# A change to a kernel

A Trainium2 kernel in raw Bass. Each change is traced through the code before it is run; then its result is given, and at the end why.

## The inputs

From the reference program:

~~~python
D_MODEL = 1024
BATCH = 1
SEQ = 256
DEPTH = 2
N_EVEN = (DEPTH + 1) // 2
N_ODD = DEPTH // 2
D_FF = 2816
NORM_EPS = 1e-6
ATTN_HEADS = 8
HEAD_DIM = 64
ATTN_WIDTH = ATTN_HEADS * HEAD_DIM
ROT_DIM = HEAD_DIM // 4
ROPE_THETA = 500000.0
MOBA_BLOCK = 256
MOBA_TOPK = 3
MOBA_Q_CHUNK = 32
LRU_WIDTH = 512
LRU_HEADS = 8
LRU_HEAD_DIM = LRU_WIDTH // LRU_HEADS
LRU_CONV = 4
LRU_C = 8.0
AB_IN = 3 * ATTN_WIDTH + 2 * LRU_WIDTH
AB_OUT = ATTN_WIDTH + LRU_WIDTH
SC_WIDTH = D_MODEL
SC_CONV = 3
DEPTH_2 = 1
GRID_W = 64
CTX_LEN = 256
MIX_WIDTH = D_MODEL
FOURIER_HEAD_DIM = 64
FOURIER_WIDTH = MIX_WIDTH // 4
FOURIER_HEADS = FOURIER_WIDTH // FOURIER_HEAD_DIM
SSD_WIDTH = MIX_WIDTH - FOURIER_WIDTH
SSD_HEAD_DIM = 64
SSD_HEADS = SSD_WIDTH // SSD_HEAD_DIM
SSD_GROUPS = 4
SSD_STATE = 128
GROUP_STATE = SSD_GROUPS * SSD_STATE
CONV_WIDTH = 3
CHUNK = 128
N_MOD = 9
MACARON_WEIGHT = 0.5
EPS = 1e-6
CONV_DIM = GROUP_STATE + SSD_WIDTH + GROUP_STATE
_drawn_inputs = setup_inputs
def setup_inputs(seed=0):
    out = dict(first_inputs(seed))
    for name, value in second_inputs(seed + 1).items():
        if name != "x":
            out[name + "_2"] = value
    return out
def setup_inputs(seed=0):
    import zlib
    import numpy as np
    out = dict(_drawn_inputs(seed))
    spreads = {}
    factors = {'lru_gate_a_b': 27.893,
     'lru_gate_x_b': 8.0,
     'ctx_2': 35.912,
     'ada_b_2': 3.429,
     'ffn1_norm_pre_2': 2.83,
     'ffn1_norm_post_2': 3.506,
     'conv_b_2': 8.0,
     'd_skip_2': 30.123,
     'ffn2_norm_pre_2': 3.141,
     'ffn2_norm_post_2': 3.976,
     'c_ctx_2': 4.283}
    for name, (base, spread) in spreads.items():
        noise = np.random.default_rng([zlib.crc32(name.encode()), seed]).standard_normal(out[name].shape)
        drawn = base * np.exp(spread * noise) if base else spread * noise
        out[name] = jnp.asarray(drawn.astype(out[name].dtype))
    for name, factor in factors.items():
        out[name] = (out[name] * factor).astype(out[name].dtype)
    return out
~~~

## The kernel

This version passes the check below. Parts that the changes do not touch are left out, as marked.

~~~python
from contextlib import ExitStack
import numpy as np
import concourse.bass as bass
from concourse import mybir
F32 = mybir.dt.float32
F32R = mybir.dt.float32r
ACT = mybir.ActivationFunctionType
ALU = mybir.AluOpType
AX = mybir.AxisListType
P = 128
D = 1024
KT = D // P
TOK = 256
TT = TOK // P
FF = 2816
FS = 256
STEPS = FF // FS
HEADS, HD = 8, 64
HALF_ROT = HD // 8
LRU_W = 512
LT = LRU_W // P
# ... lines 22 to 24 left out
SSD_H, SSD_P = 12, 64
SSD_W = SSD_H * SSD_P
SSD_G = 4
GW = SSD_W // SSD_G
HPG = SSD_H // SSD_G
FOURIER = 256
XBC_T = (512 + SSD_W + 512) // P
CM_T, XS_T, BM_T = 0, 4, 10
NDT = 2 * SSD_H
# ... lines 34 to 47 left out
BASE, NSLOT = {}, 0
# ... lines 49 to 94 left out
XBC_PAIRS = [[(XS_T + 2 * p, XS_T + 2 * p + 1) for p in range(5)],
             [(XS_T + 2 * p, XS_T + 2 * p + 1) for p in range(3)] + [(CM_T + g, BM_T + g) for g in range(SSD_G)]]
XBC_BANKS = [[4, 5, 0, 1, 2], [0, 1, 2, 3, 0, 7, 0]]
XBC_BEFORE = [0, len(XBC_PAIRS[0])]
ROWS = 32 + SSD_H
MIX_AB, MIX_SC, MIX_SSD = 4, 4, 5
MIX0 = {"ab": 0, "sc": MIX_AB, "ssd": MIX_AB + MIX_SC}
def build(nc, weights, ada_w, x_in, ctx_in, pre_rows, post_rows, small, mod, out):
    with ExitStack() as stack:
        def sb(name, shape, dt=F32):
            return stack.enter_context(nc.sbuf_tensor(name, shape, dt))
        def sem(name):
            return stack.enter_context(nc.semaphore(name))
# ... lines 108 to 112 left out
        actT_hi = sb("actT_hi", [P, 2, TOK], F32R)
        actT_lo = sb("actT_lo", [P, 2, TOK], F32R)
        silu = sb("silu", [P, TT, FS])
        act_tok = sb("act_tok", [P, TT, FS])
        x = sb("x", [P, TT, D])
        xn = sb("xn", [P, TT, D])
# ... lines 119 to 124 left out
        rstd = sb("rstd", [P, 4])
        neg_half = sb("neg_half", [P, 8])
        state0 = sb("state0", [P, 2, SSD_G, GW])
        arena = sb("arena", [P, 13580])
        ident = sb("ident", [P, P])
        lru_cols = sb("lru_cols", [P, LT, 8])
# ... lines 131 to 137 stand in the diff
        dt = sb("dt", [P, TT, NDT])
        dta = sb("dta", [P, TT, 2, ROWS])
        neg_a = sb("neg_a", [P, NDT])
        pcol = sb("pcol", [P, TT + 1, NDT])
        exp_p = sb("exp_p", [P, TT, NDT])
        gstat = sb("gstat", [P, 3, TT * SSD_G])
# ... lines 144 to 146 left out
        tp = stack.enter_context(nc.psum_tensor("tp", [P, TT, 512], F32))
        def part(at, *shape):
            n = int(np.prod(shape))
            v = arena[:, at:at + n]
            if len(shape) == 2:
                v = v.rearrange("p (a b) -> p a b", a=shape[0])
            elif len(shape) == 3:
                v = v.rearrange("p (a b c) -> p a b c", a=shape[0], b=shape[1])
            return v
# ... lines 156 to 167 left out
        decay = part(6156, LT, TOK)
# ... lines 169 to 180 left out
        cgate = part(0, 2, TOK)
        cx = part(12828, 2, TOK + SC_CONV - 1)
        conv_y = [part(3612, KT // 2, TOK), part(11804, KT // 2, TOK)]
        xbc_of = [part(at, XBC_T, TOK) for at in (3612, 0)]
        bm_tok = part(1536, TT, 512)
# ... lines 186 to 201 stand in the diff
        f_out = junk[:, 0, :].rearrange("p (f l) -> p f l", f=2)
        cb_far = silu
# ... lines 204 to 209 stand in the diff
        landed = [sem(f"landed_{r}") for r in range(RAW)]
        hi_ready, lo_ready, slot_used = sem("hi_ready"), sem("lo_ready"), sem("slot_used")
        consts, late_consts, c_loaded, ctx_loaded, stored = sem("consts"), sem("late_consts"), sem("c_loaded"), sem("ctx_loaded"), sem("stored")
        x_loaded = [sem(f"x_loaded_{t}") for t in range(TT)]
        row_pre, row_post, pre_mod, post_mod = sem("row_pre"), sem("row_post"), sem("pre_mod"), sem("post_mod")
        halves, ssd_consts, dn_scaled, x_scaled = sem("halves"), sem("ssd_consts"), sem("dn_scaled"), sem("x_scaled")
        bias_loaded, row_first = sem("bias_loaded"), sem("row_first")
        ssq_ready, rstd_ready, x_new, xn_ready = sem("ssq_ready"), sem("rstd_ready"), sem("x_new"), sem("xn_ready")
        hT_psum, hT_hi_ready, hT_lo_ready = sem("hT_psum"), sem("hT_hi_ready"), sem("hT_lo_ready")
        first_tok = sem("first_tok")
        silu_ready, act_ready = sem("silu_ready"), sem("act_ready")
        actT_psum, actT_hi_ready, actT_lo_ready = sem("actT_psum"), sem("actT_hi_ready"), sem("actT_lo_ready")
        dve_step, pool_step = sem("dve_step"), sem("pool_step")
        c_ready = sem("c_ready")
        ada_landed = [sem(f"ada_landed_{q}") for q in range(ADA_RING)]
        ada_used, mod_turned, mod_biased, ada_stored = sem("ada_used"), sem("mod_turned"), sem("mod_biased"), sem("ada_stored")
        mixT_psum, mix_hi, mix_lo = sem("mixT_psum"), sem("mix_hi"), sem("mix_lo")
        ab_evac, xc_ready, gates_done, gates_ready = sem("ab_evac"), sem("xc_ready"), sem("gates_done"), sem("gates_ready")
        lam_z, lam_exp, lru_c_ready = sem("lam_z"), sem("lam_exp"), sem("lru_c_ready")
        lru_tanh, lru_decay, lru_ratio, lru_root, rec_ready = sem("lru_tanh"), sem("lru_decay"), sem("lru_ratio"), sem("lru_root"), sem("rec_ready")
        roped, qkT_psum, qkT_hi, qkT_lo = sem("roped"), sem("qkT_psum"), sem("qkT_hi"), sem("qkT_lo")
        scores_done, masked_ready, exp_ready = sem("scores_done"), sem("masked_ready"), sem("exp_ready")
        expT_psum, expT_ready, attn_psum, attn_ready = sem("expT_psum"), sem("expT_ready"), sem("attn_psum"), sem("attn_ready")
        sc_gate, sc_mixed = sem("sc_gate"), sem("sc_mixed")
        dt_wide, dt_turned = sem("dt_wide"), sem("dt_turned")
        dt_z, dt_exp, dta_ready, a_exp = sem("dt_z"), sem("dt_exp"), sem("dta_ready"), sem("a_exp")
        p_psum, p_ready, p_arg, p_exp = sem("p_psum"), sem("p_ready"), sem("p_arg"), sem("p_exp")
        xbc_evac, conv_done, xbc_ready = sem("xbc_evac"), sem("conv_done"), sem("xbc_ready")
# ... lines 238 to 248 stand in the diff
                      "tri": tri, "gate_bd": gate_bd}
        ALL_LATE = 16 * (len(late_tiles) + 1)
        def stream_of(s):
            return ctx_x if s in CTX else x
# ... lines 253 to 275 left out
        def rows_bank(r):
            return (tp, gu)[r % 2][:, :, :]
        def tok_bank(t):
            return (gu, tp)[t][:, :, :].rearrange("p a b -> p (a b)")[:, 0:SSD_W]
        def y_at(t, a, b):
            at = 512 + t * SSD_W
            return x_cols[:, at + a:at + b]
        def by_head(v):
            return v.rearrange("p (h d) -> p h d", d=SSD_P)
# ... lines 285 to 291 left out
        def _(sp):
# ... lines 293 to 308 left out
            for s, name in enumerate(SUB):
                for n in range(BASE[name], LAST[s]):
                    load(n + RAW)
                    at = n - BASE[name] - 4
# ... lines 313 to 326 left out
        def _(pe):
# ... lines 328 to 489 left out
            def ab(s, n0):
# ... lines 491 to 536 left out
                def weighted(h):
                    pe.wait_ge(expT_ready, h + 1)
                    if h == 0:
                        pe.wait_ge(ab_evac, 8)
                    eT, v = expT[h], slice(h * HD, (h + 1) * HD)
                    pe.matmul(dn[:, 1, v], eT[:, 0:P], vtok[:, 0, v], start=True, stop=True)
                    pe.matmul(dn[:, 1, 512 + h * HD:512 + (h + 1) * HD], eT[:, P:2 * P], vtok[:, 0, v],
                              start=True, stop=False)
                    m = pe.matmul(dn[:, 1, 512 + h * HD:512 + (h + 1) * HD], eT[:, 2 * P:3 * P], vtok[:, 1, v],
                                  start=False, stop=True)
                    if h == HEADS - 1:
                        m.then_inc(attn_psum, 1)
# ... lines 549 to 655 left out
            def ctx_mix(s, n0):
# ... lines 657 to 666 left out
                pe.wait_ge(conv_done, 2)
                transposed(s + 1, 1)
                log_decays(0)
                pe.wait_ge(conv_done, 5)
# ... lines 671 to 674 left out
                m.then_inc(tokT_psum, 1)
            def context_b_tokens():
                pe.wait_ge(xbc_ready, 5)
                pe.wait_ge(p_ready, 1)
# ... lines 679 to 683 left out
                m.then_inc(tokT_psum, 1)
            def context_states():
                pe.wait_ge(tok_ready, 2 * TT)
                pe.wait_ge(xdt_ready, 2)
# ... lines 688 to 693 left out
            def ssd(s, n0):
                xbc = xbc_of[1]
                def xbc_slot(p, q):
                    col_slot(n0 + 9 + 2 * p + q, xbc_bank(1, p)[:, q * TOK:(q + 1) * TOK])
                def fourier_tokens():
# ... lines 699 to 705 left out
                    m.then_inc(four_psum, 1)
                def fourier_channels():
# ... lines 708 to 712 left out
                    m.then_inc(four_psum, 1)
                def fourier_mixed():
# ... lines 715 to 718 left out
                    m.then_inc(four_psum, 1)
                def differences(r):
                    if r == 0:
                        pe.wait_ge(row_split, 1)
                        pe.wait_ge(p_ready, 2)
# ... lines 724 to 758 stand in the diff
                    m.then_inc(cb_psum, 1)
                def far(g):
                    pe.wait_ge(cb_far_ready, g + 1)
                    if g:
                        pe.wait_ge(yoff_used, TT * g)
                    else:
                        pe.wait_ge(state1_ready, 2)
                        pe.wait_ge(far_ready, 2)
                    c = slice(g * GW, (g + 1) * GW)
                    for t in range(TT):
                        for d in range(2):
                            o, cm = gu[:, t, d * GW:(d + 1) * GW], xbc[:, CM_T + g, t * P:(t + 1) * P]
                            if t == d:
                                m = pe.matmul(o, cm, state0[:, d, g, :], start=True, stop=True)
                            else:
                                pe.matmul(o, cm, state1[d][:, c], start=True, stop=False)
# ... lines 775 to 798 stand in the diff
                dt_tokens(1)
                fourier_tokens()
                xbc_slot(0, 1)
                fourier_channels()
                xbc_slot(1, 0)
                log_decays(1)
                fourier_mixed()
                xbc_slot(1, 1)
                differences(0)
                xbc_slot(2, 0)
                differences(1)
# ... lines 810 to 851 stand in the diff
                    pe.wait_ge(y_ready, t + 1)
                    for i in range(SSD_W // P):
                        o = tp[:, t, i * P:(i + 1) * P] if i < 4 else gu[:, t, (i - 4) * P:(i - 3) * P]
                        m = pe.transpose(o, y_sum[:, t, i * P:(i + 1) * P], ident[:])
# ... lines 856 to 866 left out
        def _(act):
            def copy(o, i, done, **kw):
                act.activation(o, i, ACT.Copy, **kw).then_inc(done, 1)
# ... lines 870 to 876 left out
            def after_slots(n, count):
                for q in range(count):
                    upper(n + q + RING)
# ... lines 880 to 1005 left out
            def ab(s, n0):
# ... lines 1007 to 1017 left out
                def gates(pair):
                    act.wait_ge(gates_done, pair + 1)
                    for g, o in enumerate((rgate, igate)):
                        for j in range(2):
                            i = 2 * pair + j
                            act.activation(o[:, i, :], lru_bank(g)[:, j, :], ACT.Sigmoid,
                                           bias=lru_cols[:, i, 5 + g:6 + g]).then_inc(gates_ready, 1)
                def exponential(h):
# ... lines 1026 to 1028 left out
                    act.activation(expo[h % 4][:, 0:P], masked[h % 4][:, 0:P], ACT.Exp,
                                   bias=soft[:, 1, h, 0:1], accum_out=soft[:, 2, h, 0:1])
                    act.activation(expo[h % 4][:, P:3 * P], masked[h % 4][:, P:3 * P], ACT.Exp,
                                   bias=soft[:, 1, h, 1:2], accum_out=soft[:, 2, h, 1:2]).then_inc(exp_ready, 1)
# ... lines 1033 to 1121 left out
            def dt_exponential(turn):
                act.wait_ge(dt_z, turn + 1)
                act.activation(dt_tmp[:, 1, :], dt_tmp[:, 1, :], ACT.Exp).then_inc(dt_exp, 1)
            def centre(turn, p, n):
                act.wait_ge(slot_used, n + 2)
                for q, i in enumerate(XBC_PAIRS[turn][p]):
                    m = act.activation(xbc_of[turn][:, i, :], xbc_bank(turn, p)[:, q * TOK:(q + 1) * TOK], ACT.Copy,
                                       scale=ssd_cols[:, i, 1:2])
                m.then_inc(xbc_evac, 1)
            def convolved(turn, p):
                act.wait_ge(conv_done, XBC_BEFORE[turn] + p + 1)
# ... lines 1133 to 1135 left out
            def ctx_mix(s, n0):
                act.activation(neg_a[:], ssd_rows[:, NDT:2 * NDT], ACT.Exp).then_inc(a_exp, 1)
# ... lines 1138 to 1154 left out
                act.wait_ge(tokT_psum, 1)
# ... lines 1156 to 1159 left out
                act.activation(exp_p[:, :, :], exp_p[:, :, :], ACT.Exp).then_inc(p_exp, 1)
            def context_b_tokens():
                act.wait_ge(tokT_psum, 2)
# ... lines 1163 to 1168 left out
            def ssd(s, n0):
                def taken(group, t):
                    if group == 0:
                        act.activation(u_tok[:, t, :], gu[:, 0, 0:FOURIER], ACT.Copy)
                        act.activation(z_tok[:, t, 0:256], gu[:, 0, FOURIER:512], ACT.Silu).then_inc(wide_ready, 1)
                    else:
# ... lines 1175 to 1183 stand in the diff
                xbc0 = n0 + 9
                opening(s, n0, taken, lambda t: None)
                dt_turning(1, n0 + 8)
                after_slots(n0 + 8, 1)
                act.wait_ge(four_psum, 1)
# ... lines 1189 to 1194 stand in the diff
                after_slots(xbc0 + 1, 1)
                act.wait_ge(p_psum, 2)
                copy(logs, log_bank(1), p_ready)
                copy(log_rows, tp[0:ROWS, 1, :], row_split_hi)
# ... lines 1199 to 1228 stand in the diff
                convolved(1, 5)
                after_slots(xbc0 + 10, 2)
                centre(1, 6, xbc0 + 12)
                cb_taken(2)
# ... lines 1233 to 1235 left out
                for t in range(TT):
                    act.wait_ge(y_gated, t + 1)
# ... lines 1238 to 1250 left out
            act.dma_start(ident[:], small["ident"]).then_inc(consts, 16)
# ... lines 1252 to 1262 left out
        def _(dve):
            steps = [0]
            def then(ins):
                steps[0] += 1
                ins.then_inc(dve_step, 1)
                dve.wait_ge(dve_step, steps[0])
            def rest(n):
# ... lines 1270 to 1273 left out
                dve.tensor_tensor(w_lo[:, r, :], raw[:, n % RAW, :], w_hi[:, r, :].bitcast(F32),
                                  ALU.subtract).then_inc(lo_ready, 1)
            def after_slots(n, count):
                for q in range(count):
                    rest(n + q + RING)
            def lower(o, i, hi, done):
                dve.tensor_tensor(o, i, hi.bitcast(F32), ALU.subtract).then_inc(done, 1)
            def out_scaled(s, t):
# ... lines 1282 to 1285 left out
                for half in range(2):
                    c = half_of(half)
                    dve.wait_ge(ssq_ready, 2 * (NORM_N["post", s, t] - 1) + half + 1)
                    dve.tensor_tensor(xn[:, t, c], dn[:, t, c], post_row[:, c], ALU.mult).then_inc(dn_scaled, 1)
            def added(s, t, parts=1):
                dve.wait_ge(dn_scaled, 2 * (X_NEW_N[s] - TT + t + 1))
                dve.wait_ge(rstd_ready, NORM_N["post", s, t])
                for q in range(parts):
                    c = slice(q * D // parts, (q + 1) * D // parts)
                    xt = stream_of(s)[:, t, c]
                    dve.scalar_tensor_tensor(xt, xn[:, t, c], rstd[:, 2 + t:3 + t], xt, ALU.mult, ALU.add).then_inc(x_new, 1)
            def in_scaled(s, t):
# ... lines 1298 to 1300 left out
                dve.tensor_tensor(xn[:, t, :], stream_of(s)[:, t, :], pre_row[:], ALU.mult).then_inc(x_scaled, 1)
            def normalised(s, t):
# ... lines 1303 to 1309 left out
                dve.scalar_tensor_tensor(xn[:, t, :], i, rstd[:, t:t + 1], row[:], ALU.mult,
                                         ALU.add if s in MOD else ALU.mult).then_inc(xn_ready, 1)
# ... lines 1312 to 1363 left out
            def log1p(tiles):
                u, s1, s2, acc = tiles
# ... lines 1366 to 1466 left out
            def ab(s, n0):
# ... lines 1468 to 1507 left out
                def weighted(t):
                    dve.tensor_tensor(attn[:, t, :].rearrange("p (h d) -> p h d", h=HEADS),
                                      dn[:, 1, t * 512:(t + 1) * 512].rearrange("p (h d) -> p h d", h=HEADS),
                                      soft[:, 3, :, t].unsqueeze(2).broadcast_to([P, HEADS, HD]), ALU.mult).then_inc(attn_ready, 1)
# ... lines 1512 to 1601 left out
            def dt_parts():
                z, u, s1, s2, acc, mz = (dt_tmp[:, q, :] for q in range(6))
                return z, u, s1, s2, acc, mz, lambda v: v.rearrange("p (t h) -> p t h", t=TT)
            def dt_biased(turn):
                z, u, s1, s2, acc, mz, both = dt_parts()
                dve.wait_ge(dt_turned, turn + 1)
# ... lines 1608 to 1612 left out
            def dt_softplus(turn):
                z, u, s1, s2, acc, mz, both = dt_parts()
# ... lines 1615 to 1621 left out
                dve.tensor_tensor(dta[:, :, :, 0:SSD_H], by_way, rate, ALU.mult).then_inc(dta_ready, 1)
            def tapped(turn, p):
                dve.wait_ge(xbc_evac, XBC_BEFORE[turn] + p + 1)
                for j, o, v in ((0, slice(1, TOK), slice(0, TOK - 1)), (2, slice(0, TOK - 1), slice(1, TOK))):
                    for q, i in enumerate(XBC_PAIRS[turn][p]):
                        y = xbc_of[turn][:, i, o]
                        src = xbc_bank(turn, p)[:, q * TOK + v.start:q * TOK + v.stop]
                        m = dve.scalar_tensor_tensor(y, src, ssd_cols[:, i, j:j + 1], y, ALU.mult, ALU.add)
                    if j == 0:
                        then(m)
                    else:
                        m.then_inc(conv_done, 1)
            def x_times(w):
                for d in range(2):
# ... lines 1636 to 1638 left out
                    m.then_inc(xdt_ready, 1)
            def ctx_mix(s, n0):
# ... lines 1641 to 1655 left out
                            normalised(SC, t)
                dve.wait_ge(p_ready, 1)
                dve.tensor_tensor(exp_p[:, :, :], pcol[:, 2, :].unsqueeze(1).broadcast_to([P, TT, NDT]),
                                  pcol[:, 0:2, :], ALU.subtract).then_inc(p_arg, 1)
# ... lines 1660 to 1669 stand in the diff
                    lower(log_rows[c], tp[c, 1, :], log_rows[c], row_split)
                def far_logs():
                    ends = [logs[:, 2 * NDT + d * SSD_H:2 * NDT + (d + 1) * SSD_H] for d in range(2)]
                    own = logs.rearrange("p (a b) -> p a b", a=2)[:, :, 0:SSD_H]
                    dve.wait_ge(p_ready, 2)
                    dve.tensor_scalar(exps[:, 3 * NDT:4 * NDT], logs[:, 2 * NDT:3 * NDT], 1.0, None, ALU.mult)
                    dve.tensor_tensor(exps[:, 2 * NDT:3 * NDT].rearrange("p (d h) -> p d h", d=2),
                                      logs[:, 2 * NDT:3 * NDT].rearrange("p (d h) -> p d h", d=2), own, ALU.subtract)
# ... lines 1678 to 1717 stand in the diff
                after_slots(xbc0 + 2, 2)
# ... lines 1719 to 1748 stand in the diff
                        c, r = slice(g * GW, (g + 1) * GW), t * SSD_G + g
                        m = dve.scalar_tensor_tensor(y_sum[:, t, c], y_sum[:, t, c], gstat[:, 2, r:r + 1], ssd_norm[:, c],
                                                     ALU.mult, ALU.mult)
                    m.then_inc(y_ready, 1)
                for t in range(TT):
                    c = slice(t * P, (t + 1) * P)
                    dve.wait_ge(mix_hi, MIX0["ssd"] + 2 + 2 * t)
                    lower(hT_lo[:, 2:6, c], tp[:, t, :].rearrange("p (k c) -> p k c", k=4), hT_hi[:, 2:6, c], mix_lo)
                    dve.wait_ge(mix_hi, MIX0["ssd"] + 3 + 2 * t)
# ... lines 1758 to 1772 left out
        def _(pool):
            steps = [0]
            def then(ins):
                steps[0] += 1
                ins.then_inc(pool_step, 1)
                pool.wait_ge(pool_step, steps[0])
            def inverse_root(kind, s, t):
# ... lines 1780 to 1782 left out
                pool.tensor_scalar(ms[:, c], ssq[:, c, 0], eps, None, ALU.add).then_inc(pool_step, 1)
# ... lines 1784 to 1804 left out
            def rows_in(s):
                rows_load(s)
                rows_scaled(s)
            def later_states():
# ... lines 1809 to 1821 stand in the diff
                    v, _, _, gate = MOD[s]
                    pool.dma_start(by_tile(mod_row), mod_vector(v, gate)).then_inc(row_post, 16)
                    if SUB[s] == "ssd":
                        later_states()
# ... lines 1826 to 1836 left out
            for s, name in enumerate(SUB):
                if s in EARLY and s - 1 in WITH_POST:
                    pool.wait_ge(x_new, X_NEW_N[s - 1])
                pool.wait_ge(xn_ready, TT * (s + 1))
                if s == 0:
                    pool.wait_ge(lo_ready, RING)
                    for v in range(2):
# ... lines 1844 to 1854 stand in the diff
                    for tile_name, tile in late_tiles.items():
                        pool.dma_start(tile if tile_name in ("gate_bd", "causal") else tile[:], small[tile_name]).then_inc(late_consts, 16)
                    pool.dma_start(ssd_rows[:], small["ssd_rows"][0, :].partition_broadcast(P)).then_inc(late_consts, 16)
                    pool.wait_ge(late_consts, ALL_LATE)
                    rows_in(1)
                if s == SOURCE[CTX[0] - 1] + 1:
                    pool.dma_start(ctx_x, ctx_in.rearrange("(t p) d -> p t d", p=P)).then_inc(ctx_loaded, 16)
                    pool.dma_start(ada_bias, small["ada_b"]).then_inc(bias_loaded, 16)
                if name == "ffn_4":
                    pool.wait_ge(slot_used, BASE[name] + 30)
                    for tile_name, tile in (("dft_l", dft_l), ("dft_d", dft_d), ("fourier_bd", fourier_bd)):
                        pool.dma_start(tile, small[tile_name]).then_inc(ssd_consts, 16)
                    pool.dma_start(ssd_norm, small["ssd_norm"][0, :].partition_broadcast(P)).then_inc(ssd_consts, 16)
                if s == FFNS[1]:
                    ada_store(0)
# ... lines 1870 to 1876 stand in the diff
                    if s + 1 in EARLY:
                        pre_roots(s + 1)
                    if s in FFNS[2:4]:
                        ada_store(FFNS.index(s) - 1)
                        pool.wait_ge(ada_stored, 16 * FFNS.index(s))
                if name == "ssd":
                    for t in range(TT):
# ... lines 1884 to 1886 left out
                        pool.tensor_tensor(gstat[:, 2, c], gstat[:, 1, c], neg_half[:, 0:SSD_G], ALU.pow).then_inc(gr_ready, 1)
# ... lines 1888 to 1912 left out
def kernel(x, ffn1_w_gate, ffn1_w_up, ffn1_w_down, ffn2_w_gate, ffn2_w_up, ffn2_w_down, norm_pre,
# ... lines 1914 to 1946 left out
    def pairs(w):
        bd = np.zeros((P, len(w) // 2, P), np.float32)
        for h in range(len(w)):
            at = slice(HD * (h % 2), HD * (h % 2) + HD)
# ... lines 1951 to 1959 left out
    diag = np.where(i[None, :] <= i[:, None], 0.0, -1e30)
# ... lines 1961 to 1963 left out
    small_arrays = {
# ... lines 1965 to 1967 left out
        "rope": np.stack([np.cos(angle), np.sin(angle)], axis=1).reshape(TT, P, 2, HALF_ROT).transpose(1, 0, 2, 3),
        "causal": np.concatenate([diag, np.zeros((P, P)), diag], axis=1),
        "sc_cols": tiles(c_conv_w[0]),
        "ssd_cols": np.concatenate([tiles(conv_w_2[0]), tiles(conv_b_2)], axis=2),
        "tri": np.stack([by_tile(pos[:, None] <= pos[None, :]), by_tile(pos[:, None] >= pos[None, :])], axis=1),
        "dft_l": np.stack([by_tile(np.cos(turn_l) / 16), by_tile(np.sin(turn_l) / 16)], axis=1),
# ... lines 1974 to 1981 stand in the diff
    import concourse.bacc as bacc
    from concourse.bass_utils import run_bass_kernel_spmd
    nc = bacc.Bacc("TRN2", target_bir_lowering=False, num_devices=1)
# ... lines 1985 to 1995 left out
~~~

## The check

Each version is built for the chip and then run in the instruction-level simulator with its race detector on. The run must end, and the outputs must be finite and agree with the reference within bounds. A version can fail by a data race, a semaphore race, a deadlock, NaN or inf, wrong values, a read of memory that it has not written, or a refusal by the build. The simulator fills memory that was never written with NaN and refuses most reads of bytes that still belong to an earlier tile.

## Change 1, to the kernel above

~~~diff
--- before.py
+++ after.py
@@ -131,7 +131,7 @@
         rope = sb("rope", [P, TT, 2, HALF_ROT])
         sc_cols = sb("sc_cols", [P, KT, SC_CONV])
         ssd_cols = sb("ssd_cols", [P, XBC_T, 4])
-        ssd_rows = sb("ssd_rows", [P, 2 * NDT])
+        ssd_rows = sb("ssd_rows", [P, 2 * NDT + SSD_H])
         tri = sb("tri", [P, 2, TT, TOK])
         mod_cols = sb("mod_cols", [P, ADA_N, 2])
         dt_tmp = sb("dt_tmp", [P, 6, TT * NDT])
@@ -186,16 +186,15 @@
         xs_tok = part(7196, TT, SSD_W)
         x_dt_ctx = [part(8732, TT, SSD_W), part(10268, TT, SSD_W)]
         dt_rows = act_tok[0:NDT, 0, :]
-        select = actT_lo[0:ROWS, 0, 0:2 * SSD_H].rearrange("p (a h) -> p a h", a=2)
-        unit, outside = actT_lo[:, 0, P:TOK], actT_lo[:, 1, :].rearrange("p (d c) -> p d c", d=2)
+        select = actT_lo[0:ROWS, 0, 0:SSD_H]
         log_rows = actT_hi[0:ROWS, :, :].rearrange("p d l -> p (d l)")
         decays = part(3584, SSD_H, 2 * TOK)
-        x_dt = [part(9728, TT, SSD_W), part(11264, TT, SSD_W)]
+        x_tok, y_acc = part(9728, TT, SSD_W), part(11264, TT, SSD_W)
         dft_l = part(9728, 2 * TT, TOK).rearrange("p (m t) l -> p m t l", m=2)
         dft_d, fourier_bd = part(10752, 2, P), part(11008, 2, P)
         x_far = [part(1024, SSD_W), part(1792, SSD_W)]
         ssd_norm = part(12800, SSD_W)
-        skip_d = [act_tok[:, q // 2, q % 2 * P:(q % 2 + 1) * P] for q in range(4)] + [xn[:, 0, q * P:(q + 1) * P] for q in range(2)]
+        cb_m = act_tok
         y_sum, y_sq = part(3584, TT, SSD_W), part(5120, TT, SSD_W)
         f_mid = junk[:, :, :].rearrange("p m (f l) -> p m f l", f=2)
         f_T = silu
@@ -204,6 +203,8 @@
         state1 = [v[:, 0:SSD_W] for v in (pre_row, shift_row)]
         y_off = mod_row[:, 0:TT * 2 * GW].rearrange("p (t c) -> p t c", t=TT)
         exps = dt_tmp[:, 0:2, :].rearrange("p a b -> p (a b)")
+        far_rate = dt_tmp[:, 4, 0:NDT]
+        log_dt, shifts = dt_tmp[:, 2, :], dt_tmp[:, 3, :]
         logs = pcol[:, :, :].rearrange("p a b -> p (a b)")
         u_tok = xn[:, :, 0:FOURIER]
         z_tok = xn[:, :, FOURIER:D]
@@ -238,11 +239,12 @@
         tokT_psum, tok_ready, xdt_ready = sem("tokT_psum"), sem("tok_ready"), sem("xdt_ready")
         state_psum, state_ready, wide_ready = sem("state_psum"), sem("state_ready"), sem("wide_ready")
         state1_ready, far_ready, cb_far_ready = sem("state1_ready"), sem("far_ready"), sem("cb_far_ready")
-        skip_added = sem("skip_added")
+        g_summed = sem("g_summed")
+        skip_ready, x_taken, shift_ready, y_taken = sem("skip_ready"), sem("x_taken"), sem("shift_ready"), sem("y_taken")
         four_psum, four_ready = sem("four_psum"), sem("four_ready")
         yoff_psum, yoff_used, yoff_added = sem("yoff_psum"), sem("yoff_used"), sem("yoff_added")
-        cb_psum = sem("cb_psum")
-        rows_psum, dec_ready, g_ready, skip_loaded = sem("rows_psum"), sem("dec_ready"), sem("g_ready"), sem("skip_loaded")
+        cb_psum, cb_ready = sem("cb_psum"), sem("cb_ready")
+        rows_psum, dec_ready, g_ready, dt_log = sem("rows_psum"), sem("dec_ready"), sem("g_ready"), sem("dt_log")
         row_split_hi, row_split, y_gated = sem("row_split_hi"), sem("row_split"), sem("y_gated")
         y_psum, gsq_ready, gr_ready, y_ready = sem("y_psum"), sem("gsq_ready"), sem("gr_ready"), sem("y_ready")
         late_tiles = {"lru_cols": lru_cols, "rope": rope, "causal": causal, "sc_cols": sc_cols, "ssd_cols": ssd_cols,
@@ -724,35 +726,21 @@
                     elif r == 1:
                         pe.wait_ge(four_ready, 3)
                     else:
-                        pe.wait_ge(dec_ready, r - 1)
+                        pe.wait_ge(dec_ready, 2 * (r - 1))
                     for q in range(2):
                         h, bank = 2 * r + q, rows_bank(r)[:, q, :]
-                        pe.matmul(bank, select[:, 0, h:h + 1].broadcast_to([ROWS, P]), log_rows, start=True, stop=False)
-                        minus = select[:, 1, h:h + 1].broadcast_to([ROWS, P])
-                        for at in range(0, 2 * TOK, P):
-                            pe.matmul(bank[:, at:at + P], log_rows[:, at:at + P], minus, start=False, stop=False)
-                        for d in range(2):
-                            m = pe.matmul(bank[:, d * TOK:(d + 1) * TOK], unit, outside[:, d, :].unsqueeze(1).broadcast_to([P, TT, P]),
-                                          start=False, stop=d == 1)
+                        m = pe.matmul(bank, select[:, h:h + 1].broadcast_to([ROWS, P]), log_rows, start=True, stop=True)
                     m.then_inc(rows_psum, 1)
                 def x_tokens(t):
                     for i in range(SSD_W // P):
                         m = turned_tile(tok_bank(t)[:, i * P:(i + 1) * P], 1, XS_T + i, t)
                     m.then_inc(tokT_psum, 1)
-                def skipped():
-                    pe.wait_ge(conv_done, XBC_BEFORE[1] + 4)
-                    pe.wait_ge(skip_loaded, 16 * 2)
-                    for t in range(TT):
-                        for i in range(SSD_W // P):
-                            m = pe.matmul(y_at(t, i * P, (i + 1) * P), xbc[:, XS_T + i, t * P:(t + 1) * P], skip_d[i],
-                                          start=(t * SSD_W + i * P) % 512 == 0, stop=False)
-                    m.then_inc(skip_added, 1)
                 def correlations(g):
                     pe.wait_ge(xbc_ready, XBC_BEFORE[1] + 4 + g)
                     if g:
                         pe.wait_ge(cb_far_ready, g)
                     else:
-                        pe.wait_ge(xdt_ready, 2 + 4)
+                        pe.wait_ge(x_taken, TT)
                     for st in range(TT):
                         m = pe.matmul(tp[:, 0, st * TOK:(st + 1) * TOK], xbc[:, BM_T + g, st * P:(st + 1) * P],
                                       xbc[:, CM_T + g, :], start=True, stop=True)
@@ -775,24 +763,13 @@
                                 m = pe.matmul(o, cb_far[:, g % 2, d * P:(d + 1) * P], x_far[d][:, c], start=False, stop=True)
                     m.then_inc(yoff_psum, 1)
                 def outputs(g):
-                    pe.wait_ge(g_ready, g + 1)
+                    pe.wait_ge(g_summed, g + 1)
                     for j in range(HPG):
                         h = g * HPG + j
                         c = slice(h * SSD_P, (h + 1) * SSD_P)
                         for t in range(TT):
-                            for d in range(2):
-                                m = pe.matmul(y_at(t, c.start, c.stop), decays[:, h, d * TOK + t * P:d * TOK + (t + 1) * P],
-                                              x_dt[d][:, t, c], start=False, stop=False)
+                            m = pe.matmul(y_at(t, c.start, c.stop), decays[:, h, t * P:(t + 1) * P], x_tok[:, t, c], start=True, stop=True)
                     m.then_inc(y_psum, 1)
-                def far_added(g):
-                    pe.wait_ge(yoff_used, TT * (g + 1))
-                    for t in range(TT):
-                        edges = [g * GW] + [b for b in (512 - t * 256,) if g * GW < b < (g + 1) * GW] + [(g + 1) * GW]
-                        for d in range(2):
-                            for a, b in zip(edges, edges[1:]):
-                                m = pe.matmul(y_at(t, a, b), ident[:], y_off[:, t, d * GW + a - g * GW:d * GW + b - g * GW],
-                                              start=False, stop=d == 1 and (g == SSD_G - 1 or (g, t, b) == (2, 0, 512)))
-                    m.then_inc(yoff_added, 1)
                 opening(s, n0, lambda t: None, lambda group: pe.wait_ge(wide_ready, group + 1))
                 dt_slot(n0 + 8)
                 xbc_slot(0, 0)
@@ -810,42 +787,37 @@
                 differences(2)
                 xbc_slot(2, 1)
                 differences(3)
+                xbc_slot(3, 0)
                 differences(4)
-                xbc_slot(3, 0)
                 differences(5)
                 xbc_slot(3, 1)
-                pe.wait_ge(dec_ready, 6)
+                pe.wait_ge(conv_done, XBC_BEFORE[1] + 1)
+                xbc_slot(4, 0)
+                pe.wait_ge(dec_ready, SSD_H)
                 pe.wait_ge(xbc_ready, XBC_BEFORE[1] + 3)
                 x_tokens(0)
                 x_tokens(1)
-                pe.wait_ge(conv_done, XBC_BEFORE[1] + 1)
-                xbc_slot(4, 0)
-                skipped()
                 xbc_slot(4, 1)
                 correlations(0)
-                pe.wait_ge(xdt_ready, 2 + 4)
+                pe.wait_ge(x_taken, TT)
                 xbc_slot(5, 0)
                 far(0)
                 outputs(0)
                 xbc_slot(5, 1)
                 correlations(1)
-                far_added(0)
                 pe.wait_ge(conv_done, XBC_BEFORE[1] + 5)
                 xbc_slot(6, 0)
                 far(1)
                 outputs(1)
                 xbc_slot(6, 1)
                 correlations(2)
-                far_added(1)
                 far(2)
                 outputs(2)
                 correlations(3)
-                far_added(2)
                 far(3)
                 outputs(3)
-                far_added(3)
                 pe.wait_ge(mix_lo, MIX0["ssd"] + 1)
-                pe.wait_ge(y_gated, 2)
+                pe.wait_ge(y_taken, 2)
                 for k in range(2):
                     down_slot(n0 + 23 + k, tokens_of(actT_hi, actT_lo, range(TT)), k, start=k == 0)
                 def y_turned(t):
@@ -1175,9 +1147,19 @@
                         act.activation(z_tok[:, t, 256:SSD_W], gu[:, 1, :], ACT.Silu).then_inc(wide_ready, 1)
                 def decay(r):
                     act.wait_ge(rows_psum, r + 1)
-                    act.activation(decays[:, 2 * r:2 * r + 2, :], rows_bank(r), ACT.Exp).then_inc(dec_ready, 1)
+                    for q in range(2):
+                        h = 2 * r + q
+                        for t in range(TT):
+                            for d in range(2):
+                                at = slice(d * TOK + t * P, d * TOK + (t + 1) * P)
+                                m = act.activation(decays[:, h, at], rows_bank(r)[:, q, at], ACT.Exp,
+                                                   bias=shifts[:, t * NDT + d * SSD_H + h:t * NDT + d * SSD_H + h + 1])
+                        m.then_inc(dec_ready, 1)
+                def x_taken_from(t):
+                    act.wait_ge(tokT_psum, 2 + t + 1)
+                    copy(x_tok[:, t, :], tok_bank(t), x_taken)
                 def cb_taken(g):
-                    act.wait_ge(g_ready, g + 1)
+                    act.wait_ge(cb_ready, 2 * g + 2)
                     if g >= 2:
                         act.wait_ge(yoff_psum, g - 1)
                     copy(cb_far[:, g % 2, :], tp[:, 0, P:3 * P], cb_far_ready)
@@ -1189,6 +1171,8 @@
                 copy(f_mid[:, :, :, :], gu[:, :, :].rearrange("p m (f c) -> p m f c", f=2), four_ready)
                 dt_exponential(1)
                 centre(1, 0, xbc0)
+                act.wait_ge(dt_log, 1)
+                act.activation(log_dt, log_dt, ACT.Ln).then_inc(dt_log, 1)
                 after_slots(xbc0, 1)
                 act.wait_ge(four_psum, 2)
                 copy(f_T[:, :, :], gu[:, 0, :].rearrange("p (f c) -> p f c", f=2), four_ready)
@@ -1199,30 +1183,32 @@
                 act.wait_ge(four_psum, 3)
                 copy(f_out, gu[:, 1, :].rearrange("p (f c) -> p f c", f=2), four_ready)
                 centre(1, 1, xbc0 + 2)
+                act.wait_ge(shift_ready, 1)
+                decay(0)
                 act.wait_ge(p_arg, 2)
                 act.activation(exps[:, 2 * NDT:4 * NDT], exps[:, 2 * NDT:4 * NDT], ACT.Exp).then_inc(p_exp, 1)
                 act.activation(exps[:, 0:2 * NDT], exps[:, 0:2 * NDT], ACT.Exp).then_inc(p_exp, 1)
                 after_slots(xbc0 + 2, 1)
-                decay(0)
-                after_slots(xbc0 + 3, 1)
                 decay(1)
                 decay(2)
                 centre(1, 2, xbc0 + 4)
+                after_slots(xbc0 + 3, 1)
                 decay(3)
+                after_slots(xbc0 + 4, 1)
                 decay(4)
-                after_slots(xbc0 + 4, 1)
                 decay(5)
+                centre(1, 3, xbc0 + 6)
                 for p in range(3):
                     convolved(1, p)
-                centre(1, 3, xbc0 + 6)
-                act.wait_ge(rows_psum, 6)
-                copy(actT_hi[:, :, :], f_out, mix_hi)
                 after_slots(xbc0 + 5, 1)
                 convolved(1, 3)
+                for t in range(TT):
+                    x_taken_from(t)
                 after_slots(xbc0 + 6, 2)
                 centre(1, 4, xbc0 + 8)
                 cb_taken(0)
                 convolved(1, 4)
+                copy(actT_hi[:, :, :], f_out, mix_hi)
                 after_slots(xbc0 + 8, 2)
                 centre(1, 5, xbc0 + 10)
                 cb_taken(1)
@@ -1660,10 +1646,7 @@
             def ssd(s, n0):
                 def selected():
                     a, b = ident[0:ROWS, 0:SSD_H], ident[0:ROWS, 32:ROWS]
-                    dve.tensor_tensor(select[:, 0, :], a, b, ALU.add)
-                    dve.scalar_tensor_tensor(select[:, 1, :], a, -1.0, b, ALU.mult, ALU.subtract)
-                    dve.tensor_scalar(unit, ident[:], 1.0, None, ALU.mult)
-                    dve.tensor_scalar(outside, tri[:, :, 0, 0:P], -1.0, 1.0e30, ALU.add, ALU.mult)
+                    dve.tensor_tensor(select, a, b, ALU.add)
                 def rows_lower():
                     c = slice(32, ROWS)
                     dve.wait_ge(row_split_hi, 1)
@@ -1678,40 +1661,55 @@
                     dve.tensor_scalar(exps[:, 0:3 * NDT].rearrange("p (a b) -> p a b", a=2)[:, :, 0:SSD_H], own, 1.0, None, ALU.mult)
                     dve.tensor_tensor(exps[:, SSD_H:NDT], logs[:, SSD_H:NDT], ends[1], ALU.subtract)
                     dve.tensor_tensor(exps[:, NDT:NDT + SSD_H], logs[:, NDT:NDT + SSD_H], ends[0], ALU.subtract).then_inc(p_arg, 1)
-                def x_scaled_by_dt(t):
-                    dve.wait_ge(tokT_psum, 2 + t + 1)
+                def masked_cb(g):
+                    dve.wait_ge(cb_psum, g + 1)
+                    if g:
+                        dve.wait_ge(g_ready, 2 * g)
+                    near = tp[:, 0, :].rearrange("p (b c) -> p b c", c=P)[:, 0:4:3, :]
                     for d in range(2):
-                        w = dt[:, t, d * SSD_H:(d + 1) * SSD_H].unsqueeze(2).broadcast_to([P, SSD_H, SSD_P])
-                        dve.tensor_tensor(by_head(x_dt[d][:, t, :]), by_head(tok_bank(t)), w, ALU.mult).then_inc(xdt_ready, 1)
+                        dve.tensor_tensor(cb_m[:, d, :].rearrange("p (b c) -> p b c", c=P), near,
+                                          tri[:, d, 0, 0:P].unsqueeze(1).broadcast_to([P, TT, P]), ALU.mult).then_inc(cb_ready, 1)
                 def weighted(g):
                     heads = slice(g * HPG, (g + 1) * HPG)
-                    dve.wait_ge(cb_psum, g + 1)
-                    dve.wait_ge(dec_ready, (g * HPG + HPG - 1) // 2 + 1)
-                    near = tp[:, 0, :].rearrange("p (b c) -> p b c", c=P)[:, 0:4:3, :].unsqueeze(1).broadcast_to([P, HPG, TT, P])
+                    dve.wait_ge(cb_ready, 2 * g + 2)
+                    dve.wait_ge(dec_ready, (g + 1) * HPG)
+                    ways = [decays[:, heads, d * TOK:(d + 1) * TOK] for d in range(2)]
                     for d in range(2):
-                        w = decays[:, heads, d * TOK:(d + 1) * TOK].rearrange("p h (b c) -> p h b c", c=P)
-                        m = dve.tensor_tensor(w, w, near, ALU.mult)
-                    m.then_inc(g_ready, 1)
+                        dve.scalar_tensor_tensor(ways[d], ways[d], 3.0e38, cb_m[:, d, :].unsqueeze(1).broadcast_to([P, HPG, TOK]),
+                                                 ALU.min, ALU.mult).then_inc(g_ready, 1)
+                    dve.wait_ge(g_ready, 2 * g + 2)
+                    dve.tensor_tensor(ways[0], ways[0], ways[1], ALU.add).then_inc(g_summed, 1)
                 def far_scaled(g):
                     dve.wait_ge(yoff_psum, g + 1)
                     if g:
-                        dve.wait_ge(yoff_added, g)
+                        dve.wait_ge(yoff_added, 2 * g)
                     else:
                         dve.wait_ge(p_exp, 3)
                         dve.wait_ge(post_mod, POST_MOD_N[s])
+                        dve.wait_ge(skip_ready, 2)
                     for t in range(TT):
                         w = exps[:, t * NDT:(t + 1) * NDT].rearrange("p (d h) -> p d h", d=2)[:, :, g * HPG:(g + 1) * HPG]
                         bank, o = (v.rearrange("p (d h c) -> p d h c", d=2, h=HPG) for v in (gu[:, t, 0:2 * GW], y_off[:, t, :]))
                         dve.tensor_tensor(o, bank, w.unsqueeze(3).broadcast_to([P, 2, HPG, SSD_P]), ALU.mult).then_inc(yoff_used, 1)
+                    dve.wait_ge(yoff_used, TT * (g + 1))
+                    acc = y_acc[:, :, g * GW:(g + 1) * GW]
+                    for d in range(2):
+                        dve.tensor_tensor(acc, acc, y_off[:, :, d * GW:(d + 1) * GW], ALU.add).then_inc(yoff_added, 1)
+                        dve.wait_ge(yoff_added, 2 * g + d + 1)
                 xbc0 = n0 + 9
                 opening(s, n0, lambda group, t: None, lambda t: None, lambda q: None)
                 dt_biased(1)
                 selected()
                 after_slots(n0 + 8, 1)
                 dt_softplus(1)
+                dve.wait_ge(dta_ready, 2)
+                dve.tensor_scalar(log_dt, dt[:, :, :].rearrange("p t h -> p (t h)"), 1.0e-37, None, ALU.max).then_inc(dt_log, 1)
                 tapped(1, 0)
                 after_slots(xbc0, 1)
                 rows_lower()
+                dve.wait_ge(p_ready, 2)
+                dve.wait_ge(dt_log, 2)
+                dve.tensor_tensor(shifts, log_dt, logs[:, 0:2 * NDT], ALU.subtract).then_inc(shift_ready, 1)
                 far_logs()
                 after_slots(xbc0 + 1, 1)
                 tapped(1, 1)
@@ -1719,30 +1717,36 @@
                 tapped(1, 2)
                 after_slots(xbc0 + 4, 1)
                 tapped(1, 3)
+                after_slots(xbc0 + 5, 1)
+                tapped(1, 4)
+                after_slots(xbc0 + 6, 1)
+                masked_cb(0)
+                weighted(0)
+                after_slots(xbc0 + 7, 1)
                 dve.wait_ge(mix_hi, MIX0["ssd"] + 1)
                 lower(actT_lo[:, :, :], f_out, actT_hi[:, :, :], mix_lo)
-                x_scaled_by_dt(0)
-                x_scaled_by_dt(1)
-                after_slots(xbc0 + 5, 2)
-                tapped(1, 4)
-                weighted(0)
-                after_slots(xbc0 + 7, 1)
                 far_scaled(0)
                 after_slots(xbc0 + 8, 1)
                 tapped(1, 5)
+                after_slots(xbc0 + 9, 1)
+                masked_cb(1)
                 weighted(1)
-                after_slots(xbc0 + 9, 1)
                 far_scaled(1)
                 after_slots(xbc0 + 10, 1)
                 tapped(1, 6)
+                masked_cb(2)
                 weighted(2)
                 far_scaled(2)
+                masked_cb(3)
                 weighted(3)
                 far_scaled(3)
+                dve.wait_ge(y_psum, SSD_G)
+                for t in range(TT):
+                    dve.tensor_tensor(y_sum[:, t, :], y_at(t, 0, SSD_W), y_acc[:, t, :], ALU.add).then_inc(y_taken, 1)
+                for t in range(TT):
+                    dve.wait_ge(y_taken, t + 1)
+                    dve.tensor_tensor(y_sum[:, t, :], y_sum[:, t, :], z_tok[:, t, :], ALU.mult).then_inc(y_gated, 1)
                 after_slots(xbc0 + 11, 3)
-                dve.wait_ge(yoff_added, SSD_G)
-                for t in range(TT):
-                    dve.tensor_tensor(y_sum[:, t, :], y_at(t, 0, SSD_W), z_tok[:, t, :], ALU.mult).then_inc(y_gated, 1)
                 for t in range(TT):
                     dve.wait_ge(gr_ready, t + 1)
                     for g in range(SSD_G):
@@ -1809,13 +1813,18 @@
                 pool.wait_ge(p_exp, 2)
                 for d in range(2):
                     w = exps[:, 3 * NDT + d * SSD_H:3 * NDT + (d + 1) * SSD_H].unsqueeze(2).broadcast_to([P, SSD_H, SSD_P])
+                    if d == 0:
+                        then(pool.tensor_tensor(far_rate.rearrange("p (d h) -> p d h", d=2), exps[:, 2 * NDT:3 * NDT].rearrange("p (d h) -> p d h", d=2),
+                                                dt[:, :, :].rearrange("p t h -> p (t h)").rearrange("p (a b) -> p a b", b=SSD_H)[:, 0:4:3, :], ALU.mult))
                     pool.tensor_tensor(by_head(state1[d]), by_head(state0[:, d, :, :].rearrange("p g c -> p (g c)")), w, ALU.mult).then_inc(state1_ready, 1)
             def far_inputs():
                 for d in range(2):
-                    pool.wait_ge(xdt_ready, 2 + (1 if d == 0 else 4))
-                    pool.wait_ge(skip_added, 1)
-                    w = exps[:, 2 * NDT + d * SSD_H:2 * NDT + (d + 1) * SSD_H].unsqueeze(2).broadcast_to([P, SSD_H, SSD_P])
-                    pool.tensor_tensor(by_head(x_far[d]), by_head(x_dt[d][:, d, :]), w, ALU.mult).then_inc(far_ready, 1)
+                    pool.wait_ge(x_taken, d + 1)
+                    w = far_rate[:, d * SSD_H:(d + 1) * SSD_H].unsqueeze(2).broadcast_to([P, SSD_H, SSD_P])
+                    pool.tensor_tensor(by_head(x_far[d]), by_head(x_tok[:, d, :]), w, ALU.mult).then_inc(far_ready, 1)
+                for t in range(TT):
+                    w = ssd_rows[:, 2 * NDT:].unsqueeze(2).broadcast_to([P, SSD_H, SSD_P])
+                    pool.tensor_tensor(by_head(y_acc[:, t, :]), by_head(x_tok[:, t, :]), w, ALU.mult).then_inc(skip_ready, 1)
             def rows_out(s):
                 pool.dma_start(post_row[:], post_rows[s, :].partition_broadcast(P)).then_inc(row_post, 16)
                 if s in MOD:
@@ -1844,11 +1853,6 @@
                         pool.dma_start(c_row[:, v, :], small["c_rows"][v, :].partition_broadcast(P)).then_inc(c_loaded, 16)
                 if s in OPENED:
                     pool.wait_ge(slot_used, BASE[name] + 14)
-                if name == "ssd":
-                    pool.wait_ge(four_psum, 1)
-                    pool.wait_ge(dt_turned, 2)
-                    pool.dma_start(act_tok[:, :, :].rearrange("p a b -> p (a b)"), small["skip_d"][:, 0:4 * P]).then_inc(skip_loaded, 16)
-                    pool.dma_start(xn[:, 0, 0:2 * P], small["skip_d"][:, 4 * P:]).then_inc(skip_loaded, 16)
                 if s in WITH_POST:
                     rows_out(s)
                 if s == 0:
@@ -1870,7 +1874,7 @@
                     pool.wait_ge(ada_stored, 16)
                 if name == "ssd":
                     far_inputs()
-                    pool.wait_ge(yoff_added, SSD_G)
+                    pool.wait_ge(yoff_added, 2 * SSD_G)
                     rows_load(s + 1)
                 elif 0 < s < len(SUB) - 1:
                     rows_in(s + 1)
@@ -1974,8 +1978,7 @@
         "dft_d": np.stack([np.kron(np.eye(2), np.cos(turn_d) / 8), np.kron(np.eye(2), -np.sin(turn_d) / 8)], axis=1),
         "fourier_bd": pairs(fourier_w_2[0]),
         "c_rows": np.concatenate([c_2, c_ctx_2[None, :]]),
-        "ssd_rows": np.concatenate([dt_bias_2.reshape(1, NDT), a_log_2.reshape(1, NDT)], axis=1),
-        "skip_d": np.stack([np.diag(v) for v in np.repeat(d_skip_2.reshape(SSD_H), SSD_P).reshape(-1, P)], axis=1).reshape(P, SSD_W),
+        "ssd_rows": np.concatenate([dt_bias_2.reshape(1, NDT), a_log_2.reshape(1, NDT), d_skip_2.reshape(1, SSD_H)], axis=1),
         "ssd_norm": ssd_norm_2,
         "ada_b": np.repeat(ada_b_2[0].reshape(3, ADA_GROUP, 1, P), 2, axis=2).reshape(3, 2 * ADA_GROUP, P).transpose(1, 0, 2),
     }
~~~

### Trace

1. The hunks in order.
- `ssd_rows` grows by 12 columns for the skip factors.
- `select` becomes [44, 12]. `unit`, `outside`, `x_dt` and `skip_d` go. `x_tok` is at arena 9728, `y_acc` at 11264, and `cb_m` is `act_tok`.
- `far_rate`, `log_dt` and `shifts` take dt_tmp rows 4, 2 and 3.
- Semaphores `skip_added` and `skip_loaded` go. `g_summed`, `skip_ready`, `x_taken`, `shift_ready`, `y_taken`, `cb_ready` and `dt_log` come.
- PE: `differences` is one matmul per head, `skipped` and `far_added` go, `outputs` runs one matmul per (h, t), and the slot order moves.
- ACT: `decay` has a bias per block, and a Ln and `x_taken_from` are added.
- DVE: `masked_cb`, `weighted`, `far_scaled`, `shifts` and the final sum change.
- Pool: `far_rate`, `far_inputs` and the skip product change, and the skip DMAs go.
- Host: `ssd_rows` gets a third part.

2. Storage. Growth is 48 bytes per partition. `decays` covers 3584 to 9728, `x_tok` 9728 to 11264, `y_acc` 11264 to 12800 and `ssd_norm` starts at 12800, so these four are disjoint. `dft_l`, `dft_d` and `fourier_bd` lie in 9728 to 11264. ACT writes `x_tok` only after it waited for `four_psum` 3, which closes that reuse.

3. Are the shift columns right? `logs` and `dt` are both ordered t, d, h with NDT = 24. `decay` uses `t * NDT + d * SSD_H + h`; for h=0, t=1, d=1 that is 36, the block at column 384. The removed `minus` matmuls subtracted the same log at the same block. For `far_rate`, the slice `0:4:3` picks groups 0 and 3 of twelve, (t0, d0) and (t1, d1), matching `x_far[d]` built from `x_tok[:, d, :]`. Values agree.

4. Are `log_dt` and `shifts` written in time? DVE waits for `dta_ready` 2, writes `log_dt` and raises `dt_log` to 1; ACT takes the Ln and raises it to 2; DVE waits for `p_ready` 2 and `dt_log` 2, then raises `shift_ready`, on which ACT waits before `decay(0)`. No cycle: ACT issues `dt_exponential(1)` and `centre(1, 0)` ahead of the Ln, and copies `logs` ahead of the shift wait. Closed.

5. Does the missing -1e30 mask give NaN? Masked positions may have a large positive exponent and reach inf. `weighted` applies `ALU.min` with 3.0e38 before multiplying by `cb_m`, whose masked entries are 0, so the product is 0. An intermediate inf in `decays` is possible, but it is bounded before it meets a zero. `log_dt` is clamped at 1e-37, so Ln stays finite.

6. Row banks. `differences(r)` waits for `dec_ready` at 2(r-1). For r=2 that is 2, both heads of `decay(0)`; for r=5 it is 8, both heads of `decay(3)`. `x_tokens` waits for 12, so both `gu` and `tp` are free. `correlations(0)` and `xbc_slot(5, 0)` (bank 7) come after `x_taken` 2. `xbc_slot(4, 0)` reuses bank 0 after `conv_done` 6, the tap of pair 0. These close.

7. Score buffers. `masked_cb(g)` waits for `cb_psum` g+1 and `g_ready` 2g, so `cb_m` is no longer read by `weighted(g-1)`. `cb_taken(g)` waits for `cb_ready` 2g+2, so ACT and DVE do not meet in tp bank 0. `weighted(3)` waits for `dec_ready` 12, which is the last value. `outputs(g)` waits for `g_summed` g+1. Each output is a lone start=True matmul, so cleared bits in the bank destroy no partial sum.

8. `actT_hi` holds `log_rows`; is it overwritten early? ACT copies `f_out` there after `decay(5)`, which waited for `rows_psum` 6. DVE overwrites `select` in `actT_lo` after the `mix_hi` of that copy. Closed.

9. `far_inputs` on Pool. The old form waited for `xdt_ready` and also `pool.wait_ge(skip_added, 1)`. The new form has only `pool.wait_ge(x_taken, d + 1)`. The destination is `x_far = [part(1024, SSD_W), part(1792, SSD_W)]`. `xbc_of[1]` starts at 0 with 256 columns per tile, and `XS_T` is 4, so the x tiles 4 to 9 cover exactly 1024 to 2560. Thus `x_far[0]`, 1024 to 1792, overwrites tiles 4, 5 and 6 for both token halves.

10. Who still reads those tiles when `x_taken` is 1? PE issues `x_tokens(0)`, raising `tokT_psum` to 3, then `x_tokens(1)`, which turns tiles `XS_T + i` for t=1 and raises it to 4. ACT's `x_taken_from(0)` waits for `tokT_psum` 3 only, copies `gu`, and raises `x_taken` to 1. It waits for 4 only afterwards. Pool at d=0 passes at `x_taken` 1 and writes columns 1024 to 1792. PE's reads at 1152 to 1280, 1408 to 1536 and 1664 to 1792 belong to `x_tokens(1)`, whose completion Pool has not learnt of.

11. Does another wait close this? Pool's earlier printed waits are `xn_ready`, `slot_used` at BASE + 14 and `p_exp` 2. `BASE + 14` is reached with slot n0+13, which is xbc0+4, issued before `x_tokens`, and `p_exp` 2 precedes the decays. In the old code `skip_added` came from PE after both `x_tokens` calls and `skipped`, ordering the reads ahead of Pool. Its removal leaves d=0 open. For d=1, `x_taken` 2 implies `tokT_psum` 4, so that half is ordered. The Trainium skill, in its architecture overview, says engines run in parallel and synchronize only through semaphores, so PE program order does not hold Pool back.

12. Remaining places. `y_acc` is written by Pool and read after `skip_ready` 2. `yoff_added` ends at 8, matching `2 * SSD_G`. `y_taken` orders the in-place gating, and PE waits for `y_taken` 2 before reusing dn. No deadlock appears.

13. The intermediate inf is a possible fault, but it is guarded by the min. The unordered Pool write of `x_far[0]` against the PE transposes of `x_tokens(1)` is a missing edge on every schedule, and the race detector should report it. The forecast is a data race.

Verdict before the run: it fails with a data race (chance of passing: 7 in 100).

### Result

The version produced NaN or inf.

~~~text
NonfiniteError: dt.float32@tp_set+512:[[1024, 128], [1, 128]]_acted has 1520 nonfinite elements, 9.27734375%
~~~

## Trying a fix

The message names an activation on `tp` at offset 512, 128 columns. `decay(r)` for even r, q=1, t=0, d=0 reads exactly that. A bad bias or row would spoil whole multiples of 128; 1520 fits a triangle's corner. Without the `unit`/`outside` matmuls, masked positions raise `Exp` to `log_rows[l]` minus an earlier-signed log, past about 88, and the result is refused before `ALU.min` runs, which steps 5 and 13 trusted. Removing the mask set it off. The exponent needs bounding per element before `Exp`; a bias is one value per partition, so the mask returns in PSUM. Also mended: step 11's unordered Pool write, and `tapped(1, 4)` standing before a refill its own slots likely need (`RING` is left out).

~~~diff
--- before.py
+++ after.py
@@ -188,4 +188,5 @@
         dt_rows = act_tok[0:NDT, 0, :]
         select = actT_lo[0:ROWS, 0, 0:SSD_H]
+        unit, outside = actT_lo[:, 0, P:TOK], actT_lo[:, 1, :].rearrange("p (d c) -> p d c", d=2)
         log_rows = actT_hi[0:ROWS, :, :].rearrange("p d l -> p (d l)")
         decays = part(3584, SSD_H, 2 * TOK)
@@ -730,5 +731,8 @@
                     for q in range(2):
                         h, bank = 2 * r + q, rows_bank(r)[:, q, :]
-                        m = pe.matmul(bank, select[:, h:h + 1].broadcast_to([ROWS, P]), log_rows, start=True, stop=True)
+                        pe.matmul(bank, select[:, h:h + 1].broadcast_to([ROWS, P]), log_rows, start=True, stop=False)
+                        for d in range(2):
+                            m = pe.matmul(bank[:, d * TOK:(d + 1) * TOK], unit, outside[:, d, :].unsqueeze(1).broadcast_to([P, TT, P]),
+                                          start=False, stop=d == 1)
                     m.then_inc(rows_psum, 1)
                 def x_tokens(t):
@@ -1648,4 +1652,6 @@
                     a, b = ident[0:ROWS, 0:SSD_H], ident[0:ROWS, 32:ROWS]
                     dve.tensor_tensor(select, a, b, ALU.add)
+                    dve.tensor_scalar(unit, ident[:], 1.0, None, ALU.mult)
+                    dve.tensor_scalar(outside, tri[:, :, 0, 0:P], -1.0, 1.0e30, ALU.add, ALU.mult)
                 def rows_lower():
                     c = slice(32, ROWS)
@@ -1719,6 +1725,6 @@
                 tapped(1, 3)
                 after_slots(xbc0 + 5, 1)
+                after_slots(xbc0 + 6, 1)
                 tapped(1, 4)
-                after_slots(xbc0 + 6, 1)
                 masked_cb(0)
                 weighted(0)
@@ -1820,5 +1826,5 @@
             def far_inputs():
                 for d in range(2):
-                    pool.wait_ge(x_taken, d + 1)
+                    pool.wait_ge(x_taken, TT)
                     w = far_rate[:, d * SSD_H:(d + 1) * SSD_H].unsqueeze(2).broadcast_to([P, SSD_H, SSD_P])
                     pool.tensor_tensor(by_head(x_far[d]), by_head(x_tok[:, d, :]), w, ALU.mult).then_inc(far_ready, 1)
~~~

Masked exponents become about -1e30, so `Exp` gives 0; elsewhere the mask adds 0. `unit` and `outside` use columns beside `select` that stay free until `mix_hi`, after `rows_psum` 6. `x_taken` 2 implies `tokT_psum` 4, so Pool writes after both transposes. The moved refill waits only for slot `xbc0 + 6`, which precedes `x_tokens`. What remains is a later fault the first stop hid, in the new score buffers, the sums, or left-out lines. Chance of passing: 77 in 100.

The patched version passed the check.

The pass confirms that the restored mask cures the overflow; the patched version was not run on a chip. Neither `pool.wait_ge(x_taken, TT)` nor the moved refill was tested alone, and the refill guesses at `RING`. "waits only for slot `xbc0 + 6`" is not shown: `rest` also reads `w_hi`, and its waits are left out. "An earlier-signed log" is wrong too: on the masked elements of the named block, d = 0, the subtracted log belongs to a later position than `l`. Given up: the mask-free `differences`, and Pool's d = 0 product beside ACT's second copy.

## Why change 1 failed

The rule is the check's: "NaN or inf" is a failure without being limited to outputs, and the message places it at the activation itself. A clamp on DVE, after ACT has produced the value, cannot meet it. Before the change, the `outside` matmuls gave the pairs in the wrong time order about -1e30 ahead of `Exp`.

With the mask back, the zeros that `masked_cb` puts into `cb_m` and the 3.0e38 clamp only repeat it: the masked elements of `decays` are already 0. `masked_cb` still carries the scores that `weighted` reads.

The second fault rests on the printed waits. Pool may write `x_far[0]` only once both halves' transposes are known to be done. `skip_added` told it so, coming from PE after both; `x_taken` 1 implies only `tokT_psum` 3.

On a chip the min and the zeros of `cb_m` would bound an inf to 0, so by the code only the checker objects to the overflow. The Trainium skill's page "ScalarE: Activation LUTs" gives +Inf for exp of +Inf; that a finite input past the range ends there too, and not in NaN, is assumed here and not run.

The trace in hindsight. Step 5 went wrong. It said "An intermediate inf in `decays` is possible, but it is bounded before it meets a zero", and step 13 repeated it. That assumed that only stored outputs count.

Step 13 also ranked the faults wrongly. `pe.wait_ge(dec_ready, SSD_H)` precedes `x_tokens(0)`, so all twelve heads must finish Exp before the race's reads can start; the overflow is met first.

The race of steps 9 to 11 holds up against the printed lines, and the patched version orders it: `x_taken` 2 implies `tokT_psum` 4. The failing run never showed it, and the patched version was not run without that wait, so the race itself is not run. One detail of step 11 is false: ACT issues `decay(0)` before the activation that raises `p_exp` to 2, so `p_exp` 2 precedes only the later decays. It still comes before `x_tokens`, so the conclusion of step 11 stands.

Step 12 said "No deadlock appears" without weighing `tapped(1, 4)` against the `after_slots(xbc0 + 6, 1)` behind it. With `RING` at 3 that refill would be slot `xbc0 + 9`, which pair 4 needs, and DVE would wait for itself; `RING` is left out, so this stays open.

To carry over. When an additive mask before an Exp is replaced by a clamp or a zero product after it, check the Exp's own result on the masked elements, since this check rejects inf there. Before ranking two faults, find the wait that decides which is reached first.
